# Interleaving the second pair of merged-row transposes with the start of the second block's output-projection stream on the tensor engine

A Trainium2 kernel in raw Bass, reviewed for correctness before it was run.

## The reference

~~~python
import jax, jax.numpy as jnp
from jax import lax
import numpy as np
D_MODEL = 1024
BATCH = 1
SEQ = 256
DEPTH = 1
D_MIX = D_MODEL
D_CONV = D_MIX // 2
D_RET = D_MIX - D_CONV
N_RET_HEADS = 4
RET_HEAD_DIM = D_RET // N_RET_HEADS
CONV_WIDTH = 31
CHUNK = 128
D_FF = ((8 * D_MODEL // 3 + 255) // 256) * 256
D_PLE = 256
ROPE_BASE = 10000.0
EPS = 1e-6
D_IN = 2 * D_CONV + 4 * D_RET
def rmsnorm(x, w):
    xf = x.astype(jnp.float32)
    y = xf * lax.rsqrt(jnp.mean(xf * xf, axis=-1, keepdims=True) + EPS)
    return (y * w.astype(jnp.float32)).astype(x.dtype)
def layernorm(x, w, b):
    xf = x.astype(jnp.float32)
    mu = jnp.mean(xf, axis=-1, keepdims=True)
    var = jnp.mean(jnp.square(xf - mu), axis=-1, keepdims=True)
    y = (xf - mu) * lax.rsqrt(var + EPS)
    return (y * w.astype(jnp.float32) + b.astype(jnp.float32)).astype(x.dtype)
def rotary(t, pos):
    half = t.shape[-1] // 2
    freqs = ROPE_BASE ** (-jnp.arange(half, dtype=jnp.float32) / half)
    ang = pos[:, None] * freqs[None, :]
    cos = jnp.cos(ang)[None, :, None, :]
    sin = jnp.sin(ang)[None, :, None, :]
    t1, t2 = t[..., :half], t[..., half:]
    return jnp.concatenate([t1 * cos - t2 * sin, t1 * sin + t2 * cos], axis=-1)
def conformer_conv(u_a, u_b, dw_w, dw_b, ln_w, ln_b):
    u = u_a * jax.nn.sigmoid(u_b)
    y = lax.conv_general_dilated(
        u, dw_w[:, None, :].astype(u.dtype), window_strides=(1,),
        padding=[(CONV_WIDTH - 1, 0)],
        dimension_numbers=("NWC", "WIO", "NWC"),
        feature_group_count=D_CONV)
    y = y + dw_b
    y = layernorm(y, ln_w, ln_b)
    return jax.nn.silu(y)
def chunkwise_retention(q, k, v):
    b, s, h, dh = q.shape
    nc = s // CHUNK
    log_g = jnp.log(1.0 - 2.0 ** (-5.0 - jnp.arange(h, dtype=jnp.float32)))
    idx = jnp.arange(CHUNK, dtype=jnp.float32)
    rel = idx[:, None] - idx[None, :]
    decay_in = jnp.where(rel >= 0, jnp.exp(log_g[:, None, None] * jnp.maximum(rel, 0.0)), 0.0)
    q_decay = jnp.exp(log_g[:, None] * (idx + 1.0))[None, :, :, None]
    k_decay = jnp.exp(log_g[:, None] * (CHUNK - 1.0 - idx))[None, :, :, None]
    chunk_decay = jnp.exp(log_g * CHUNK)[None, :, None, None]
    def to_chunks(t):
        return t.reshape(b, nc, CHUNK, h, dh).transpose(1, 0, 3, 2, 4)
    def step(state, qkv):
        qc, kc, vc = qkv
        scores = jnp.einsum("bhid,bhjd->bhij", qc, kc) * decay_in[None]
        inner = jnp.einsum("bhij,bhjd->bhid", scores, vc)
        cross = jnp.einsum("bhid,bhde->bhie", qc, state) * q_decay
        new_state = state * chunk_decay + jnp.einsum("bhjd,bhje->bhde", kc * k_decay, vc)
        return new_state, inner + cross
    state0 = jnp.zeros((b, h, dh, dh), jnp.float32)
    _, out = lax.scan(step, state0, (to_chunks(q), to_chunks(k), to_chunks(v)))
    return out.transpose(1, 0, 3, 2, 4).reshape(b, s, h, dh)
def retention_group(hq, hk, hv, hg):
    b, s, _ = hq.shape
    shp = (b, s, N_RET_HEADS, RET_HEAD_DIM)
    pos = jnp.arange(s, dtype=jnp.float32)
    q = rotary(hq.reshape(shp).astype(jnp.float32), pos)
    k = rotary(hk.reshape(shp).astype(jnp.float32), pos) * (RET_HEAD_DIM ** -0.5)
    v = hv.reshape(shp).astype(jnp.float32)
    o = chunkwise_retention(q, k, v)
    o = o * lax.rsqrt(jnp.mean(o * o, axis=-1, keepdims=True) + EPS)
    o = o.reshape(b, s, D_RET).astype(hg.dtype)
    return jax.nn.silu(hg) * o
def first_inputs(seed: int = 0) -> dict:
    key = jax.random.key(seed)
    ks = jax.random.split(key, 20)
    f32 = jnp.float32
    def nrm(k, shape, scale):
        return jax.random.normal(k, shape, f32) * scale
    def gain(k, shape):
        return 1.0 + 0.01 * jax.random.normal(k, shape, f32)
    L = DEPTH
    return {
        "x": nrm(ks[0], (BATCH, SEQ, D_MODEL), 1.0),
        "p": nrm(ks[1], (DEPTH, BATCH, SEQ, D_PLE), 1.0),
        "mix_pre_norm": gain(ks[2], (L, D_MODEL)),
        "w_in": nrm(ks[3], (L, D_MODEL, D_IN), D_MODEL ** -0.5),
        "conv_dw_w": nrm(ks[4], (L, CONV_WIDTH, D_CONV), CONV_WIDTH ** -0.5),
        "conv_dw_b": nrm(ks[5], (L, D_CONV), 0.01),
        "conv_ln_w": gain(ks[6], (L, D_CONV)),
        "conv_ln_b": nrm(ks[7], (L, D_CONV), 0.01),
        "w_out": nrm(ks[8], (L, D_MIX, D_MODEL), D_MIX ** -0.5),
        "mix_post_norm": gain(ks[9], (L, D_MODEL)),
        "ffn_pre_norm": gain(ks[10], (L, D_MODEL)),
        "w_ffn_gate": nrm(ks[11], (L, D_MODEL, D_FF), D_MODEL ** -0.5),
        "w_ffn_up": nrm(ks[12], (L, D_MODEL, D_FF), D_MODEL ** -0.5),
        "w_ffn_down": nrm(ks[13], (L, D_FF, D_MODEL), D_FF ** -0.5),
        "ffn_post_norm": gain(ks[14], (L, D_MODEL)),
        "w_ple_gate": nrm(ks[15], (L, D_MODEL, D_MODEL), D_MODEL ** -0.5),
        "w_ple_proj": nrm(ks[16], (L, D_PLE, D_MODEL), D_PLE ** -0.5),
        "ple_post_norm": gain(ks[17], (L, D_MODEL)),
    }
def first_block(x, p, mix_pre_norm, w_in, conv_dw_w, conv_dw_b, conv_ln_w, conv_ln_b,
              w_out, mix_post_norm, ffn_pre_norm, w_ffn_gate, w_ffn_up, w_ffn_down,
              ffn_post_norm, w_ple_gate, w_ple_proj, ple_post_norm):
    for i in range(DEPTH):
        h = rmsnorm(x, mix_pre_norm[i])
        u = h @ w_in[i]
        c0, c1 = D_CONV, 2 * D_CONV
        u_a, u_b = u[..., :c0], u[..., c0:c1]
        hq = u[..., c1:c1 + D_RET]
        hk = u[..., c1 + D_RET:c1 + 2 * D_RET]
        hv = u[..., c1 + 2 * D_RET:c1 + 3 * D_RET]
        hg = u[..., c1 + 3 * D_RET:]
        y_conv = conformer_conv(u_a, u_b, conv_dw_w[i], conv_dw_b[i], conv_ln_w[i], conv_ln_b[i])
        y_ret = retention_group(hq, hk, hv, hg)
        y = jnp.concatenate([y_conv, y_ret], axis=-1) @ w_out[i]
        x = x + rmsnorm(y, mix_post_norm[i])
        h = rmsnorm(x, ffn_pre_norm[i])
        f = (jax.nn.silu(h @ w_ffn_gate[i]) * (h @ w_ffn_up[i])) @ w_ffn_down[i]
        x = x + rmsnorm(f, ffn_post_norm[i])
        e = jax.nn.sigmoid(x @ w_ple_gate[i]) * (p[i].astype(x.dtype) @ w_ple_proj[i])
        x = x + rmsnorm(e, ple_post_norm[i])
    return x
GRID_W = 64
MEM_LEN = 256
HG_HEADS = 8
HG_DIM = 128
HG_WIDTH = HG_HEADS * HG_DIM
HG_CHUNK = 64
NA_HEADS = 8
NA_DIM = 64
NA_WIDTH = NA_HEADS * NA_DIM
NA_KH = 8
NA_KW = 16
CA_HEADS = 4
CA_DIM = 128
CA_WIDTH = CA_HEADS * CA_DIM
N_BRANCH = 3
D_FF_2 = 2816
CONV_W = 3
F_FLOOR = 1e-12
MASK_NEG = -1e30
IN_SIZES = (HG_WIDTH,) * 5 + (NA_WIDTH,) * 3 + (CA_WIDTH,) + (D_MODEL,) * N_BRANCH
IN_COLS = sum(IN_SIZES)
def rmsnorm_2(x, g):
    xf = x.astype(jnp.float32)
    y = xf * lax.rsqrt(jnp.mean(xf * xf, axis=-1, keepdims=True) + EPS)
    return (y * g.astype(jnp.float32)).astype(x.dtype)
def to_heads(a, n):
    b, t, w = a.shape
    return a.reshape(b, t, n, w // n).transpose(0, 2, 1, 3)
def split_cols(a):
    return jnp.split(a, np.cumsum(IN_SIZES)[:-1].tolist(), axis=-1)
def gla_chunk_scan(q, k, v, log_f):
    b, h, t, dk = q.shape
    dv = v.shape[-1]
    n = t // HG_CHUNK
    def chunks(a):
        return jnp.moveaxis(a.reshape(b, h, n, HG_CHUNK, a.shape[-1]), 2, 0)
    tri = jnp.tril(jnp.ones((HG_CHUNK, HG_CHUNK), dtype=bool))[:, :, None]
    def step(S, inp):
        qc, kc, vc, gc = inp
        cum = jnp.cumsum(gc, axis=2)
        diff = cum[:, :, :, None, :] - cum[:, :, None, :, :]
        decay = jnp.where(tri, jnp.exp(jnp.where(tri, diff, 0.0)), 0.0)
        scores = jnp.einsum('bhtk,bhsk,bhtsk->bhts', qc, kc, decay)
        o = jnp.einsum('bhts,bhsv->bhtv', scores, vc) + jnp.einsum('bhtk,bhkv->bhtv', qc * jnp.exp(cum), S)
        last = cum[:, :, -1:, :]
        S = jnp.exp(last[:, :, 0, :, None]) * S + jnp.einsum('bhsk,bhsv->bhkv', kc * jnp.exp(last - cum), vc)
        return S, o
    S0 = jnp.zeros((b, h, dk, dv), q.dtype)
    _, o = lax.scan(step, S0, (chunks(q), chunks(k), chunks(v), chunks(log_f)))
    return jnp.moveaxis(o, 0, 2).reshape(b, h, t, dv)
def hgrn2_branch(zq, zi, zf_fwd, zf_bwd, zg, lb, gnorm, w_o):
    f32 = jnp.float32
    dt = zq.dtype
    b, t = zq.shape[:2]
    q = to_heads(jax.nn.silu(zq.astype(f32)) * HG_DIM ** -0.5, HG_HEADS)
    v = to_heads(zi.astype(f32), HG_HEADS)
    def one_direction(zf, lb_d, reverse):
        zf = zf.astype(f32)
        f = lb_d + (1.0 - lb_d) * jax.nn.sigmoid(zf)
        log_f = jnp.log(jnp.maximum(f, F_FLOOR))
        k = (1.0 - lb_d) * jax.nn.sigmoid(-zf)
        ins = (q, to_heads(k, HG_HEADS), v, to_heads(log_f, HG_HEADS))
        if reverse:
            ins = tuple(jnp.flip(a, axis=2) for a in ins)
            return jnp.flip(gla_chunk_scan(*ins), axis=2)
        return gla_chunk_scan(*ins)
    o = one_direction(zf_fwd, lb[0], False) + one_direction(zf_bwd, lb[1], True)
    o = rmsnorm_2(o.transpose(0, 2, 1, 3), gnorm)
    gate = jax.nn.silu(zg.astype(f32)).reshape(o.shape)
    o = (o * gate).reshape(b, t, HG_WIDTH).astype(dt)
    return o @ w_o
def neighbourhood_attention(zq, zk, zv, rpb, w_o):
    b, t, _ = zq.shape
    rows = t // GRID_W
    kh = min(NA_KH, rows)
    r = np.arange(rows)
    row_idx = np.clip(r - kh // 2, 0, rows - kh)[:, None] + np.arange(kh)[None, :]
    c = np.arange(GRID_W)
    col_start = np.clip(c - NA_KW // 2, 0, GRID_W - NA_KW)
    col_mask = (c[None, :] >= col_start[:, None]) & (c[None, :] < col_start[:, None] + NA_KW)
    dr = row_idx - r[:, None] + (NA_KH - 1)
    dc = np.clip(c[None, :] - c[:, None], -(NA_KW - 1), NA_KW - 1) + (NA_KW - 1)
    bias = rpb[:, dr[:, None, :, None], dc[None, :, None, :]]
    def grid(a):
        return a.reshape(b, rows, GRID_W, NA_HEADS, NA_DIM)
    q = grid(zq) * NA_DIM ** -0.5
    k = grid(zk)[:, row_idx]
    v = grid(zv)[:, row_idx]
    s = jnp.einsum('brqhd,brkwhd->bhrqkw', q, k).astype(jnp.float32) + bias.astype(jnp.float32)
    s = jnp.where(col_mask[:, None, :], s, MASK_NEG)
    p = jax.nn.softmax(s.reshape(b, NA_HEADS, rows, GRID_W, kh * GRID_W), axis=-1)
    p = p.reshape(s.shape).astype(zv.dtype)
    o = jnp.einsum('bhrqkw,brkwhd->brqhd', p, v).reshape(b, t, NA_WIDTH)
    return o @ w_o
def memory_cross_attention(zq, mem_n, w_kv, w_o):
    b, t, _ = zq.shape
    m = mem_n.shape[1]
    q = zq.reshape(b, t, CA_HEADS, CA_DIM) * CA_DIM ** -0.5
    kv = (mem_n @ w_kv).reshape(b, m, 2, CA_HEADS, CA_DIM)
    s = jnp.einsum('bthd,bmhd->bhtm', q, kv[:, :, 0]).astype(jnp.float32)
    p = jax.nn.softmax(s, axis=-1).astype(zq.dtype)
    o = jnp.einsum('bhtm,bmhd->bthd', p, kv[:, :, 1]).reshape(b, t, CA_WIDTH)
    return o @ w_o
def conv_ffn(h, w_up, conv_w, conv_b, w_down):
    t = h.shape[1]
    u = h @ w_up
    up = jnp.pad(u, ((0, 0), (CONV_W // 2, CONV_W // 2), (0, 0)))
    u = sum(up[:, j:j + t] * conv_w[j] for j in range(CONV_W)) + conv_b
    a, g = jnp.split(u, 2, axis=-1)
    return (jax.nn.gelu(a) * g) @ w_down
def second_inputs(seed: int = 0) -> dict:
    key = jax.random.key(seed)
    ks = jax.random.split(key, 19)
    def nrm(k, shape, scale):
        return jax.random.normal(k, shape, jnp.float32) * scale
    return {
        'x': nrm(ks[0], (BATCH, SEQ, D_MODEL), 1.0),
        'mem': nrm(ks[1], (BATCH, MEM_LEN, D_MODEL), 1.0),
        'norm_mix': 1.0 + nrm(ks[2], (DEPTH, D_MODEL), 0.02),
        'w_in': nrm(ks[3], (DEPTH, D_MODEL, IN_COLS), D_MODEL ** -0.5),
        'hg_lb_logits': nrm(ks[4], (DEPTH, 2, HG_WIDTH), 1.0),
        'hg_gnorm': 1.0 + nrm(ks[5], (DEPTH, HG_DIM), 0.02),
        'w_hg_o': nrm(ks[6], (DEPTH, HG_WIDTH, D_MODEL), HG_WIDTH ** -0.5),
        'na_rpb': nrm(ks[7], (DEPTH, NA_HEADS, 2 * NA_KH - 1, 2 * NA_KW - 1), 0.1),
        'w_na_o': nrm(ks[8], (DEPTH, NA_WIDTH, D_MODEL), NA_WIDTH ** -0.5),
        'mem_norm': 1.0 + nrm(ks[9], (D_MODEL,), 0.02),
        'w_mem_kv': nrm(ks[10], (DEPTH, D_MODEL, 2 * CA_WIDTH), D_MODEL ** -0.5),
        'w_ca_o': nrm(ks[11], (DEPTH, CA_WIDTH, D_MODEL), CA_WIDTH ** -0.5),
        'w_out': nrm(ks[12], (DEPTH, D_MODEL, D_MODEL), D_MODEL ** -0.5),
        'norm_ffn': 1.0 + nrm(ks[13], (DEPTH, D_MODEL), 0.02),
        'w_up': nrm(ks[14], (DEPTH, D_MODEL, 2 * D_FF_2), D_MODEL ** -0.5),
        'conv_w': nrm(ks[15], (DEPTH, CONV_W, 2 * D_FF_2), CONV_W ** -0.5),
        'conv_b': nrm(ks[16], (DEPTH, 2 * D_FF_2), 0.01),
        'w_down': nrm(ks[17], (DEPTH, D_FF_2, D_MODEL), D_FF_2 ** -0.5),
        'norm_final': 1.0 + nrm(ks[18], (D_MODEL,), 0.02),
    }
def second_block(x, mem, norm_mix, w_in, hg_lb_logits, hg_gnorm, w_hg_o, na_rpb, w_na_o, mem_norm,
              w_mem_kv, w_ca_o, w_out, norm_ffn, w_up, conv_w, conv_b, w_down, norm_final):
    p_lb = jax.nn.softmax(hg_lb_logits.astype(jnp.float32), axis=0)
    lower_bounds = jnp.clip(jnp.cumsum(p_lb, axis=0) - p_lb[0], 0.0, 1.0)
    mem_n = rmsnorm_2(mem, mem_norm)
    for l in range(DEPTH):
        h = rmsnorm_2(x, norm_mix[l])
        (hq, hi, hff, hfb, hg, nq, nk, nv, cq, g_hg, g_na, g_ca) = split_cols(h @ w_in[l])
        y_hg = hgrn2_branch(hq, hi, hff, hfb, hg, lower_bounds[l], hg_gnorm[l], w_hg_o[l])
        y_na = neighbourhood_attention(nq, nk, nv, na_rpb[l], w_na_o[l])
        y_ca = memory_cross_attention(cq, mem_n, w_mem_kv[l], w_ca_o[l])
        merged = jax.nn.sigmoid(g_hg) * y_hg + jax.nn.sigmoid(g_na) * y_na + jax.nn.sigmoid(g_ca) * y_ca
        x = x + merged @ w_out[l]
        x = x + conv_ffn(rmsnorm_2(x, norm_ffn[l]), w_up[l], conv_w[l], conv_b[l], w_down[l])
    return rmsnorm_2(x, norm_final)
def setup_inputs(seed=0):
    out = dict(first_inputs(seed))
    for name, value in second_inputs(seed + 1).items():
        if name != "x":
            out[name + "_2"] = value
    return out
def reference(
    x, p, mix_pre_norm, w_in, conv_dw_w, conv_dw_b, conv_ln_w, conv_ln_b, w_out, mix_post_norm,
    ffn_pre_norm, w_ffn_gate, w_ffn_up, w_ffn_down, ffn_post_norm, w_ple_gate, w_ple_proj,
    ple_post_norm, mem_2, norm_mix_2, w_in_2, hg_lb_logits_2, hg_gnorm_2, w_hg_o_2, na_rpb_2,
    w_na_o_2, mem_norm_2, w_mem_kv_2, w_ca_o_2, w_out_2, norm_ffn_2, w_up_2, conv_w_2, conv_b_2,
    w_down_2, norm_final_2,
):
    x = first_block(
        x, p, mix_pre_norm, w_in, conv_dw_w, conv_dw_b, conv_ln_w, conv_ln_b, w_out,
        mix_post_norm, ffn_pre_norm, w_ffn_gate, w_ffn_up, w_ffn_down, ffn_post_norm,
        w_ple_gate, w_ple_proj, ple_post_norm,
    )
    return second_block(
        x, mem_2, norm_mix_2, w_in_2, hg_lb_logits_2, hg_gnorm_2, w_hg_o_2, na_rpb_2, w_na_o_2,
        mem_norm_2, w_mem_kv_2, w_ca_o_2, w_out_2, norm_ffn_2, w_up_2, conv_w_2, conv_b_2,
        w_down_2, norm_final_2,
    )
_drawn_inputs = setup_inputs
def setup_inputs(seed=0):
    import zlib
    import numpy as np
    out = dict(_drawn_inputs(seed))
    spreads = {}
    factors = {'mix_pre_norm': 4.206,
     'conv_dw_b': 4.367,
     'conv_ln_w': 7.924,
     'conv_ln_b': 8.0,
     'mix_post_norm': 7.139,
     'ffn_pre_norm': 7.204,
     'ffn_post_norm': 8.0,
     'ple_post_norm': 27.666,
     'norm_mix_2': 8.0,
     'hg_gnorm_2': 8.0,
     'na_rpb_2': 33.574,
     'mem_norm_2': 21.428,
     'norm_ffn_2': 19.438,
     'conv_b_2': 39.753,
     'norm_final_2': 21.562}
    for name, (base, spread) in spreads.items():
        noise = np.random.default_rng([zlib.crc32(name.encode()), seed]).standard_normal(out[name].shape)
        drawn = base * np.exp(spread * noise) if base else spread * noise
        out[name] = __import__('jax').numpy.asarray(drawn.astype(out[name].dtype))
    for name, factor in factors.items():
        out[name] = (out[name] * factor).astype(out[name].dtype)
    return out
~~~

## The kernel before

This version passed the check below.

Parts that the change does not touch are left out, as marked.

~~~python
from contextlib import ExitStack
import numpy as np
import concourse.bass as bass
from concourse import mybir
P = 128
D = 1024
S = 256
KT = D // P
DC = 512
DFF = 2816
FT = DFF // P
CW = 31
PACKED = (1, 2, 3)
TAPS = 4
PACKS = 8
UW = TAPS * (PACKS - 1) + S
EPS = 1e-6
HG = 8
NA = 8
CA = 4
RET = 4
RAW = 3
UNITS = 4
UB = 8
SBUF_WORDS = 52912
ARENA_KIB = 84
PJ = 3
ALU = mybir.AluOpType
ACT = mybir.ActivationFunctionType
# ... lines 30 to 32 left out
AX = mybir.AxisListType
STAGES = [
# ... lines 35 to 51 left out
FILLS = [(name, j, nb, who) for name, first, n, nb, who in STAGES for j in range(first, first + n)]
RING = [n for n, f in enumerate(FILLS) if f[3] != "acc"]
INDEX = {(name, j): n for n, (name, j, _, _) in enumerate(FILLS)}
MERGES = ("hg", "ca", "na")
ROW_BANKS = {"g": (0, 1), "o": (PJ - 1, PJ)}
MERGED_BANKS = (PJ + 1, PJ + 2, 0, 1)
WIDE = ("ff", "up")
WIDE_FILLS = [(name, j) for name, j, _, _ in FILLS if name in WIDE]
WIDE_BANKS = ((6, 7), (0, 1))
SUM_BANKS = (PJ, 2)
# ... lines 62 to 79 left out
FIRST_BLOCK = [sum(f[2] for f in FILLS[:n]) for n in range(len(FILLS) + 1)]
NBLOCKS = FIRST_BLOCK[-1]
NSLOTS = NBLOCKS // 16
NUNITS = NBLOCKS // UB
_ENDS = sorted({FIRST_BLOCK[n + 1] for n in range(len(FILLS)) if FIRST_BLOCK[n + 1]} | {UB * (u + 1) for u in range(NUNITS)})
STEP = {end: n + 1 for n, end in enumerate(_ENDS)}
# ... lines 86 to 89 left out
_BUSY = [(INDEX[("hi", 0)], INDEX[("cq", 1)])]
_DVE_ONLY = [(INDEX[("conv", 0)], INDEX[("wout", 0)]),
# ... lines 92 to 94 left out
_POOL_ONLY = [(INDEX[("ghg", 0)], INDEX[("ghg", 0)]),
# ... lines 96 to 105 left out
LO_ENGINE = [_lo_engine(u) for u in range(NUNITS)]
STATS = [("ln_mean", 0), ("ln_var", 1)]
STAT = {name: n for n, (name, _) in enumerate(STATS)}
ROOTS = [name for name, _ in STATS if name != "ln_mean"]
SQ_BEFORE = {name: sum(c for _, c in STATS[:n]) for n, (name, _) in enumerate(STATS)}
VEC_SIZES = [("dw_w", 4 * CW), ("dw_b", 4), ("ln_w", 4), ("ln_b", 4), ("lb", 16), ("gnorm", 1),
             ("dw_p", len(PACKED) * 4 * PACKS), ("conv_w", 3 * 44), ("conv_b", 44)]
VEC = {}
for _n, _c in VEC_SIZES:
    VEC[_n] = sum(c for n, c in VEC_SIZES[:len(VEC)])
NVEC = sum(c for _, c in VEC_SIZES)
GAINS = ("mix_pre", "mem", "mix_post", "ffn_pre", "ffn_post", "ple_post", "mix2", "ffn2", "final")
TOKEN_NORMS = [("mix_pre", 0), ("mix_pre", 1), ("mem", 0), ("mem", 1),
# ... lines 119 to 121 left out
NORM = {key: n for n, key in enumerate(TOKEN_NORMS)}
SUMS = ("wout", "down", "ple", "wout2", "down2")
NORMED = ("first", "mem", "wout", "ple", "wout2")
TURNS = ("first", "mem", "wout", "down", "ple", "merged", "wout2")
HALVED = ("wout2", "down2")
CONST = {"ident": 0, "m512": P, "m128": 2 * P, "eye": 3 * P, "mask": 3 * P + 32}
NPARAM = 3 * P + 32
LEVELS = [1, 2, 4, 8, 16, 32, 64]
MASKED = 5
NCONST = NPARAM + MASKED * 32
# ... lines 132 to 141 left out
def program(nc, x_tok, mem_tok, pt, wstream, wproj, vecs, gains, consts, rope_tab, decay_tab, rpb, out, toep, uconv):
    ctx = ExitStack()
    with ctx:
        def sb(name, shape):
            return ctx.enter_context(nc.sbuf_tensor(name, [P] + shape, F32))
        def sem(name):
            return ctx.enter_context(nc.semaphore(name))
        base = nc.sbuf_base
        fence = sb("fence", [SBUF_WORDS])
        top = [(base + 31) // 32 * 32]
        def place(name, shape, dt=F32, offset=None):
            size = int(np.prod(shape)) * 4
            if offset is None:
                offset = top[0]
                top[0] += (size + 31) // 32 * 32
# ... lines 157 to 159 left out
        w_lo = place("w_lo", [UNITS, UB, P], R32)
        h_both = place("h", [KT, 2, S], R32)
        h = h_both[:].rearrange("p k b s -> p b k s")
        arena = (top[0] + 127) // 128 * 128
        top[0] = arena + 1024 * ARENA_KIB
        raw = place("raw", [RAW, 16, P])
        x = place("x", [2, D])
        y = place("y", [KT, S])
        sq = place("sq", [KT, S])
        vec = place("vec", [NVEC])
        con = place("con", [NCONST])
# ... lines 171 to 197 left out
        rope = at(49, "rope", 2, S)
        mem_n = at(51, "mem_n", 2, KT, S, dt=R32)
        u4 = at(51, "u4", len(PACKED) * 4, UW)
        w_conv = at(67, "w_conv", len(PACKED), 4 * PACKS, 32)
        mem = at(25, "mem", 2, D)
        mix = at(35, "mix", 2, KT, S, dt=R32)
        ff = at(0, "ff", 2, FT, S, dt=R32)
        w_ple = at(9, "w_ple", 2, D)
# ... lines 206 to 224 left out
        hg_sq = at(24, "hg_sq", HG, S)
        merged = at(24, "merged", 2, D)
        o_hg_s = at(32, "o_hg_s", 2, HG, S, dt=R32)
        merged_s = at(32, "merged_s", 2, KT, S, dt=R32)
        probs = at(48, "probs", 2, 2 * S)
        probs_t = at(52, "probs_t", 2, 2 * S)
# ... lines 231 to 240 left out
        ring = ctx.enter_context(nc.psum_tensor("ring", [P, PJ + 1, 2, S], F32))
        pj = [ring[:, i] for i in range(PJ)]
        st = ring[:, PJ].rearrange("p a s -> p (a s)")
        acc = ctx.enter_context(nc.psum_tensor("acc", [P, 2, D], F32))
# ... lines 245 to 333 left out
        p_ready = sem("p_ready")
        turned = sem("turned")
        pt_ready = sem("pt_ready")
        scored = sem("scored")
# ... lines 338 to 374 left out
        def turned_part(name, k):
            first, second = divmod(k, 2)
            return (second, first) if name == "merged" else (first, second)
        def row_banks(name, j):
            return [flat(ring[:, b]) for b in filled_banks(fi(name, j))]
        def turned_h(name, k, part):
            tt, q = turned_part(name, k)
            whole = {"mem": mem_n, "merged": merged_s}.get(name, h)
            return whole[:, part, 4 * q:4 * q + 4, tt * P:tt * P + P]
        def turned_bank(name, k):
# ... lines 385 to 394 left out
        SC_RET, SC_RO = 0, RET
        SC_LEVEL = 2 * RET
        SC_CROSS = SC_LEVEL + 1 + len(LEVELS)
        SC_HGO = SC_CROSS + 4
# ... lines 399 to 403 left out
        SIDE_FILLS = [(name, j) for name, j, _, _ in FILLS if name in ("hi", "hg", "nq", "nk", "nv", "cq")]
        LEVEL_AFTER = {1: 0, 3: 1, 5: 2, 7: 3, 9: 4, 11: 5, 12: 6}
        DIAGONAL_AFTER, CROSS_AFTER = 0, 13
        HEADS = [("ca", i) for i in range(CA)] + [("na", i) for i in range(NA)]
        NHEADS = len(HEADS)
        MERGE_UNIT = first_unit("ghg")
        MERGE_SLOTS = (end_unit("ona", 1) - MERGE_UNIT) // 2
        ENDS_AT = {((FIRST_BLOCK[n + 1]) // UB - MERGE_UNIT) // 2 - 1: (name, j) for n, (name, j, nb, _) in enumerate(FILLS)
                   if nb and name[1:] in MERGES}
        TURN_SLOT = MERGE_SLOTS - 2
# ... lines 414 to 552 left out
        def _(act):
            A = nc.scalar.activation
# ... lines 555 to 614 left out
            def wait_fill(name, j, behind=True):
# ... lines 616 to 621 left out
                if behind:
                    feed(behind_target(n))
            def copy_fill(name, j, dst, func=None, view=None):
                wait_fill(name, j)
                src = bank(name, j)[:]
                if func is None:
                    nc.scalar.copy(dst, src).then_inc(freed["act"], 1)
                else:
# ... lines 630 to 836 left out
            def att_turn(a):
                act.wait_ge(turned, a + 1)
                if a >= 2:
                    act.wait_ge(pv_done, a - 1)
# ... lines 841 to 857 left out
            for s in range(MERGE_SLOTS):
# ... lines 859 to 861 left out
                if s == TURN_SLOT + 1:
                    turned_hi("merged", 0)
                    turned_hi("merged", 1)
                name, j = ENDS_AT.get(s, ("", 0))
                if name[:1] == "g":
# ... lines 867 to 871 left out
                att_slot(s)
            turned_hi("merged", 2)
            turned_hi("merged", 3)
            prime(ACT.Sqrt)
            feed(end_unit("wout2"))
# ... lines 877 to 915 left out
        def _(dve):
            V = nc.vector
# ... lines 918 to 981 left out
            def half_eps(stage):
                h = HALVED.index(stage)
                dve.wait_ge(part_ready, h + 1)
                V.tensor_scalar(part[:, h, 1:2], part[:, h, 0:1], EPS, None, ALU.add).then_inc(part_eps, 1)
            def turned_lo(stage, k):
                dve.wait_ge(t_hi, 4 * TURNS.index(stage) + k + 1)
# ... lines 988 to 1022 left out
            def taps(count):
                for _ in range(count):
                    left = [j for j in range(4) if tap_of[j] < CW and j < tiles_in[0]]
                    if left:
                        tap(min(left, key=lambda j: (tap_of[j], j)))
            dve.wait_ge(pad_ready, 1)
            for j in range(4):
# ... lines 1030 to 1183 left out
            for j in range(4):
# ... lines 1185 to 1187 left out
                q_scaled.append(link(V.tensor_scalar(q_s[:, 2 * j:2 * j + 2], q_s[:, 2 * j:2 * j + 2],
                                                     float(P) ** -0.5, None, ALU.mult)))
            k_scaled = []
            for d, (stage, f, k, q) in enumerate((("hff", f_f, k_f, q_f), ("hfb", f_b, k_b, q_b))):
                for j in range(4):
# ... lines 1193 to 1199 left out
                    for t in (2 * j, 2 * j + 1):
                        c = d * 8 + t
                        scaled = link(V.tensor_scalar(k[:, t], k[:, t], lb[:, 5, c:c + 1], None, ALU.mult))
                    k_scaled.append(scaled)
                    after(last)
                    last = link(V.tensor_scalar(f[:, two], f[:, two], 1e-12, None, ALU.max))
                    if d:
                        after(k_scaled[4 + j])
# ... lines 1208 to 1223 left out
            def grow(i):
# ... lines 1225 to 1230 left out
                ba, bb_ = halves(f_b)
                bc = lambda t: t[:, :, 0:1].to_broadcast([P, nb, b])
                qf, qb, kf, kb = halves(q_f)[1], halves(q_b)[0], halves(k_f)[0], halves(k_b)[1]
                V.tensor_tensor(qf, qf, bc(fa), ALU.mult)
# ... lines 1235 to 1266 left out
            def att_logits(a):
# ... lines 1268 to 1271 left out
                if a >= 2:
                    dve.wait_ge(turned, a - 1)
                if HEADS[a][0] == "na":
                    for t in range(2):
                        d0 = (3 - 2 * t - 1) * 64
                        rows = lambda v: v.rearrange("p (r c) -> p r c", c=64)
                        n = link(V.scalar_tensor_tensor(out=rows(probs[:, par, t * S:t * S + S]),
                                                        in0=rows(sc[par][:, t * S:t * S + S]), scalar=64.0 ** -0.5,
# ... lines 1280 to 1286 left out
                after(n)
                V.tensor_scalar(soft[:, par, 0], soft[:, par, 0], scale, None, ALU.mult).then_inc(logits_ready, 1)
            def att_norm(a):
                par = a % 2
                dve.wait_ge(exp_ready, a + 1)
                after(link(V.reciprocal(soft[:, par, 2], soft[:, par, 1])))
                for t in range(2):
                    ins = V.tensor_scalar(probs[:, par, t * S:t * S + S], probs[:, par, t * S:t * S + S],
                                          soft[:, par, 2, t:t + 1], None, ALU.mult)
                ins.then_inc(p_ready, 1)
            def att_lo(a):
# ... lines 1298 to 1305 left out
            def merge_products(kind, j):
# ... lines 1307 to 1310 left out
                for tt, src in enumerate(row_banks("o" + kind, j)):
                    dst = merged if kind == "hg" else q_tok
                    if kind == "na":
                        after(added["ca", j, tt])
# ... lines 1315 to 1321 left out
                for tt in range(2):
                    if tt:
                        wait_read(dve, "o" + kind, j)
                    else:
                        after(products[0])
                    ins = V.tensor_tensor(merged[:, tt, c], merged[:, tt, c], q_tok[:, tt, c], ALU.add)
                    if kind == "na":
                        ins.then_inc(merge_full, 1)
                    else:
                        added[kind, j, tt] = link(ins)
            for s in range(MERGE_SLOTS):
# ... lines 1333 to 1335 left out
                if s == TURN_SLOT + 1:
                    turned_lo("merged", 0)
                    turned_lo("merged", 1)
                name, j = ENDS_AT.get(s, ("", 0))
                if name[:1] == "o":
# ... lines 1341 to 1343 left out
                if 2 <= s < NHEADS + 2:
                    att_lo(s - 2)
            turned_lo("merged", 2)
            turned_lo("merged", 3)
            feed(end_unit("wout2"))
            wait_gain("ffn2")
# ... lines 1350 to 1408 left out
            dve.wait_ge(scaled_near, 1)
            V.tensor_scalar(y_tok[:, 1, near], y_tok[:, 1, near], sums[:, 2, n:n + 1], None, ALU.mult
                            ).then_inc(out_ready, 1)
        @block.tensor
        def _(pe):
            mm = nc.tensor.matmul
            at_block = [0]
            PASSES = ((0, 0), (0, 1), (1, 0))
# ... lines 1417 to 1428 left out
            def open_fill(name, j):
# ... lines 1430 to 1436 left out
                return wide(name, j) if name in WIDE else bank(name, j)
            def tile_out(dst, src, kts=KT, ready=None, turn=0):
                for n in range(kts):
                    kt = (n + turn) % kts
                    w = take()
                    if ready is not None:
                        ready(n)
                    for i, (a, b) in enumerate(PASSES):
                        last = mm(dst, w[a], src[:, b, kt], start=n == 0 and i == 0, stop=n == kts - 1 and i == 2)
                    step(last, at_block[0])
            def first_pair(name, j, stage):
                b = open_fill(name, j)
                for i in range(2):
                    u = at_block[0] // UB
                    at_block[0] += UB
                    for n, (w, part_of) in enumerate(((w_hi, 0), (w_lo, 0), (w_hi, 1))):
                        if n == 0:
                            pe.wait_ge(hi_ready, u + 1)
                        if n == 1:
                            pe.wait_ge(lo_ready[LO_ENGINE[u]], lo_count(u, LO_ENGINE[u]))
                        for kt in range(KT):
                            if i == 0 and n == 0 and kt % 4 == 0:
                                pe.wait_ge(t_hi, 4 * TURNS.index(stage) + 3 + kt // 4)
                            if i == 0 and n == 2 and kt % 4 == 0:
                                wait_turned(stage, 2 + kt // 4)
                            last = mm(b[:, i], w[:, u % UNITS, kt], h[:, part_of, kt], start=n == 0 and kt == 0,
                                      stop=n == 2 and kt == KT - 1)
                    step(last, at_block[0])
            def wide_pair(name, j, ready=None):
                b = open_fill(name, j)
                for i in range(2):
# ... lines 1468 to 1470 left out
                    pe.wait_ge(hi_ready, u + 1)
                    for kt in range(KT):
                        if i == 0 and j == 0 and ready is not None:
                            ready(kt)
                        mm(both, w_hi[:, u % UNITS, kt], h_both[:, kt].rearrange("p a s -> p (a s)"),
                           start=kt == 0, stop=False)
                    pe.wait_ge(lo_ready[LO_ENGINE[u]], lo_count(u, LO_ENGINE[u]))
                    for kt in range(KT):
                        last = mm(b[:, i, 0], w_lo[:, u % UNITS, kt], h[:, 0, kt], start=False, stop=kt == KT - 1)
                    step(last, at_block[0])
            def split_pair(name, stage, turns):
                b = open_fill(name, 0)
                first = at_block[0] // UB
                for tt in range(2):
                    c = slice(tt * P, tt * P + P)
                    for half in range(2):
                        if tt == 0 and half == 1:
                            turns()
                        wait_turned(stage, 2 * tt + half)
                        for i in range(2):
                            u = first + i
                            if tt == 0 and half == 0:
                                pe.wait_ge(hi_ready, u + 1)
                            for kt in range(4 * half, 4 * half + 4):
                                mm(b[:, i, :, c], w_hi[:, u % UNITS, kt], h_both[:, kt, :, c],
                                   start=tt == 0 and kt == 0, stop=False)
                for i in range(2):
                    u = first + i
                    pe.wait_ge(lo_ready[LO_ENGINE[u]], lo_count(u, LO_ENGINE[u]))
                    for kt in range(KT):
                        last = mm(b[:, i, 0], w_lo[:, u % UNITS, kt], h[:, 0, kt], start=False, stop=kt == KT - 1)
                    at_block[0] += UB
                    step(last, at_block[0])
            def pair(name, j, src, kts=KT, ready=None, turn=0):
                b = open_fill(name, j)
                tile_out(b[:, 0], src, kts, ready if j == 0 else None, turn)
                tile_out(b[:, 1], src, kts, None, turn)
            def token_pair(name, j, src, between=None):
                b = open_fill(name, j)
                start = at_block[0]
                ws = [take(2) for _ in range(KT)]
                for tt in range(2):
                    for kt in range(KT):
                        if between is not None and (tt, kt) in between:
                            between[tt, kt]()
                        for i, (wa, xa) in enumerate(PASSES):
                            last = mm(b[:, tt], src[:, xa, kt, tt * P:tt * P + P], ws[kt][wa],
                                      start=kt == 0 and i == 0, stop=kt == KT - 1 and i == 2)
                        if tt == 1:
                            step(last, start + 2 * kt + 2)
            def wait_turned(name, k):
                pe.wait_ge(freed["dve"], freed_count(fi(name + "_x", k), "dve"))
            def h_turned(name):
                def ready(kt):
                    if kt % 4 == 0:
                        wait_turned(name, 2 + kt // 4)
                return ready
            def turn(name, k, src):
                b = flat(open_fill(name + "_x", k))
                tt, q = turned_part(name, k)
                if name in NORMED:
                    pe.wait_ge(t_full, 4 * NORMED.index(name) + k + 1)
                elif name == "merged":
                    pe.wait_ge(merge_full, k + 1)
                else:
                    pe.wait_ge(x_ready, 2 * SUMS.index(name) + tt + 1)
                for c in range(4):
                    t = (4 * q + c) * P
                    last = nc.tensor.transpose(b[:, c * P:c * P + P], src[:, tt, t:t + P], mat("ident"))
                last.then_inc(t_turned, 1)
            def stream(name, src, kts, ready, head=0, tail=4, ahead_of=None):
                first = first_unit(name)
                assert at_block[0] == UB * first
                order = [(i, (tt,)) for tt in range(2) for i in range(head)]
                order += [(i, (0, 1)) for i in range(head, kts - tail)]
                order += [(i, (0,)) for i in range(kts - tail, kts)]
                last_units = range(kts - 3 if name in HALVED else kts, kts)
                order += [(i, (1,)) for i in range(kts - tail, kts) if i not in last_units]
                for place_in_order, (i, tts) in enumerate(order):
                    if ahead_of is not None and place_in_order in ahead_of:
                        for k in ahead_of[place_in_order][1]:
                            turn(ahead_of[place_in_order][0], k, x)
                    u = first + i
                    if 0 in tts:
                        pe.wait_ge(lo_ready[LO_ENGINE[u]], lo_count(u, LO_ENGINE[u]))
                    for tt in tts:
                        ready(i, tt)
                        for p, (a, b) in enumerate(((0, 0), (0, 1), (1, 0))):
                            w = (w_hi, w_lo)[a]
                            for g in range(2):
                                last = mm(acc[:, tt, 512 * g:512 * g + 512], src(b, i, tt),
                                          w[:, u % UNITS, 4 * g:4 * g + 4].rearrange("p a b -> p (a b)"),
                                          start=i == 0 and p == 0, stop=i == kts - 1 and p == 2)
                        if tt == 0 and i == kts - 1:
                            last.then_inc(acc_done, 1)
                    if 1 in tts:
                        at_block[0] += UB
                        step(last, at_block[0])
                for g in range(2):
                    for i in last_units:
                        u = first + i
                        for p, (a, b) in enumerate(((0, 0), (0, 1), (1, 0))):
                            w = (w_hi, w_lo)[a]
                            last = mm(acc[:, 1, 512 * g:512 * g + 512], src(b, i, 1),
                                      w[:, u % UNITS, 4 * g:4 * g + 4].rearrange("p a b -> p (a b)"),
                                      start=False, stop=i == kts - 1 and p == 2)
                        if g:
                            at_block[0] += UB
                            step(last, at_block[0])
                    if g == 0 and name in HALVED:
                        last.then_inc(acc_half, 1)
            def wait_stat(name):
                if STAT[name]:
                    pe.wait_ge(stat_read, STAT[name])
            def warm(n, where):
                for _ in range(4 * n):
                    mm(where, mat("ident"), mat("ident"), start=True, stop=True)
            pe.wait_ge(ones_ready, 1)
            pe.wait_ge(load_gain["mix_pre"], 16)
            for half in range(2):
                last = mm(sc[half][:], rstd[0:1, 0:P], pre_row[0:1, 512 * half:512 * half + 512], start=True, stop=True)
            last.then_inc(pre_spread, 1)
            pe.wait_ge(load_ident, 16)
            warm(1, sc[2][:, 0:P])
            for k in range(4):
                turn("first", k, y_tok)
            first_pair("conv", 0, "first")
            pe.wait_ge(load_params, 32)
            for j in range(1, 4):
                pair("conv", j, h)
            for j in range(4):
                pair("qk", j, h)
            def conv_packed(i, t):
                for m in range(PACKS):
                    for g in range(4):
                        last = mm(sc[t][32 * g:32 * g + 32, 0:S], w_conv[:, i, g * PACKS + m],
                                  u4[:, 4 * i + g, TAPS * m:TAPS * m + S], start=m == 0, stop=m == PACKS - 1)
                last.then_inc(packed_conv, 1)
            token_pair("v", 0, h)
            pe.wait_ge(w_conv_ready, len(PACKED))
            pe.wait_ge(conv_loaded, 16 * TAPS)
            for i, t in enumerate(PACKED):
                conv_packed(i, t)
            turn("mem", 0, y_tok)
            token_pair("v", 1, h)
            turn("mem", 1, y_tok)
            pe.wait_ge(packed_out, len(PACKED))
            pe.wait_ge(conv_ready, 1)
# ... lines 1619 to 1628 left out
            last.then_inc(stat_done, 1)
            turn("mem", 2, y_tok)
            pe.wait_ge(rope_ready, 2)
            for hd in range(RET):
# ... lines 1633 to 1636 left out
            tile_out(fill[:, 0], h)
            turn("mem", 3, y_tok)
            tile_out(fill[:, 1], h)
            for hd in range(RET):
# ... lines 1641 to 1659 left out
            def wout_ready(i, tt):
                if tt == 0 and i == 0:
                    pe.wait_ge(ret_full, RET)
                if tt == 0 and i % 2 == 0:
                    pe.wait_ge(mix_ready, i // 2 + 1)
            stream("wout", lambda b, i, tt: mix[:, b, i, tt * P:tt * P + P], KT, wout_ready)
            def proj(k):
                b = flat(open_fill("proj", k))
# ... lines 1668 to 1673 left out
            proj(0)
            turn("wout", 0, y_tok)
            turn("wout", 1, y_tok)
            proj(1)
            proj(2)
            turn("wout", 2, y_tok)
            turn("wout", 3, y_tok)
            proj(3)
            for j in range(22):
                wide_pair("ff", j, h_turned("wout"))
            def ff_kt(first, wide_name):
                def ready(i, tt):
                    if i == 0 and tt == 1:
                        wait_summed(pe, wide_name, 20)
                    if tt == 0:
                        pe.wait_ge(ff_ready, first + i + 1)
                return ready
            def ff_part(b, i, tt):
                return ff[:, b, i, tt * P:tt * P + P]
            def h_part(b, i, tt):
                return h[:, b, i, tt * P:tt * P + P]
            def ple_ready(i, tt):
                if i % 4 == 0:
                    wait_turned("down", 2 * tt + i // 4)
            stream("down", ff_part, FT, ff_kt(0, "ff"), ahead_of={FT - 4 + 7: ("down", (0, 1))})
            stream("ple", h_part, KT, ple_ready, head=4, tail=2, ahead_of={3: ("down", (2, 3))})
            def turns_of(tt):
                def turns():
                    turn("ple", 2 * tt, y_tok)
                    turn("ple", 2 * tt + 1, y_tok)
                return turns
            token_pair("memv", 0, mem_n)
# ... lines 1706 to 1822 left out
            def att_transpose(a):
# ... lines 1824 to 1826 left out
                for jt in range(2):
                    for t in range(2):
                        last = nc.tensor.transpose(sc[2][:, jt * S + t * P:jt * S + t * P + P],
                                                   probs[:, a % 2, t * S + jt * P:t * S + jt * P + P],
                                                   mat("ident"))
                last.then_inc(turned, 1)
            def att_values(a):
                kind, i = HEADS[a]
# ... lines 1835 to 1837 left out
                    pe.wait_ge(pt_ready, a + 1)
                    pe.wait_ge(att_ready, CA + i // 2)
                    for jt in range(2):
                        for lo in (0, 64):
                            c = (i - 1) * 64 + lo
                            last = mm(sc[3][lo:lo + 64, 0:S], v_na[:, jt, c:c + 64],
                                      probs_t[:, lo // 64, jt * S:jt * S + S], start=jt == 0, stop=jt == 1)
                            if jt == 1:
                                last.then_inc(pv_done, 1)
                    return
                pe.wait_ge(pt_ready, a + 1)
                if i:
                    pe.wait_ge(att_ready, i)
                v = mem_v[:, :, i * P:(i + 1) * P]
                for jt in range(2):
                    last = mm(sc[3][:, 0:S], v[:, jt], probs_t[:, a % 2, jt * S:jt * S + S],
                              start=jt == 0, stop=jt == 1)
                last.then_inc(pv_done, 1)
            def att_slot(i):
                if i < NHEADS:
                    att_scores(i)
                if 1 <= i <= NHEADS:
                    att_transpose(i - 1)
                if 2 <= i < NHEADS + 2:
                    att_values(i - 2)
            def merge_rows(name, j, src, kts, ready=None):
                banks = row_banks(name, j)
                open_fill(name, j)
                for kt in range(kts):
                    u, c = at_block[0] // UB, 4 * (kt % 2)
                    if c == 0:
                        pe.wait_ge(lo_ready[LO_ENGINE[u]], lo_count(u, LO_ENGINE[u]))
                    if ready is not None:
                        ready(kt)
                    for tt in range(2):
                        for part, w in ((0, w_hi), (0, w_lo), (1, w_hi)):
                            last = mm(banks[tt], src[:, part, kt, tt * P:tt * P + P],
                                      w[:, u % UNITS, c:c + 4].rearrange("p a b -> p (a b)"),
                                      start=kt == 0 and part == 0 and w is w_hi, stop=kt == kts - 1 and part == 1)
                    if c:
                        at_block[0] += UB
                        step(last, at_block[0])
                    if kt % 4 == 3:
                        s = (at_block[0] // UB - MERGE_UNIT) // 2 - 1
                        if s == TURN_SLOT:
                            turn("merged", 0, merged)
                            turn("merged", 1, merged)
                        att_slot(s)
            pe.wait_ge(hg_root, 1)
            for j in range(2):
                merge_rows("ghg", j, h, KT)
                merge_rows("ohg", j, o_hg_s, KT, lambda kt: pe.wait_ge(hg_split, kt // 2 + 1))
            for j in range(2):
                merge_rows("gca", j, h, KT)
                pe.wait_ge(att_ready, 4)
                merge_rows("oca", j, o_ca, 4)
            for j in range(2):
                merge_rows("gna", j, h, KT)
                pe.wait_ge(att_ready, 8)
                merge_rows("ona", j, o_na, 4)
            turn("merged", 2, merged)
            turn("merged", 3, merged)
            def merged_kt(i, tt):
                if i % 4 == 0:
                    wait_turned("merged", 2 * (i // 4) + tt)
            stream("wout2", lambda b, i, tt: merged_s[:, b, i, tt * P:tt * P + P], KT, merged_kt)
            def far_turns():
                turn("wout2", 2, y_tok)
                turn("wout2", 3, y_tok)
            turn("wout2", 0, y_tok)
            turn("wout2", 1, y_tok)
            warm(1, st[:, 0:P])
            split_pair("up", "wout2", far_turns)
            for j in range(1, 22):
                wide_pair("up", j)
            stream("down2", ff_part, FT, ff_kt(FT, "up"))
def host_layout(inputs):
    f = np.float32
    def blocks(w, cols):
        k = w.shape[0] // P
        return [[w[kt * P:(kt + 1) * P, m * P:(m + 1) * P] for kt in range(k)] for m in cols]
    def token_blocks(w, pairs):
        k = w.shape[0] // P
        return [[w[kt * P:(kt + 1) * P, m * P:(m + 1) * P] for kt in range(k) for m in (2 * q, 2 * q + 1)]
                for q in pairs]
    def quarter_rows(w, first):
        return [[w[kt * P:(kt + 1) * P, m * P:(m + 1) * P] for m in range(first, first + 4)] for kt in range(w.shape[0] // P)]
    def row_blocks(w, turn=0):
        k = w.shape[0] // P
        return [[w[kt * P:(kt + 1) * P, m * P:(m + 1) * P] for m in range(8)] for kt in [(n + turn) % k for n in range(k)]]
    def vecs(a, tiles):
        return np.asarray(a, f).reshape(-1, tiles, P).transpose(2, 0, 1).reshape(P, -1)
    g = {k: np.asarray(v) for k, v in inputs.items()}
    w_in, w_in2 = g["w_in"][0], g["w_in_2"][0]
    stream = []
    def add(*tiles):
        for t in tiles:
            stream.extend(t)
    a = blocks(w_in, range(24))
    for j in range(4):
        add(a[j], a[4 + j])
    add(*a[8:16], *token_blocks(w_in, (8, 9)), *a[20:24])
    w_kv = g["w_mem_kv_2"][0]
    add(*blocks(w_kv, range(4)))
    add(*row_blocks(g["w_out"][0]))
    gate, up = blocks(g["w_ffn_gate"][0], range(FT)), blocks(g["w_ffn_up"][0], range(FT))
    for j in range(FT):
        add(gate[j], up[j])
    add(*row_blocks(g["w_ffn_down"][0]))
    add(*row_blocks(g["w_ple_gate"][0]))
    add(*token_blocks(w_kv, (2, 3)))
    b = blocks(w_in2, range(80))
    add(*b[0:8], *b[16:32], *token_blocks(w_in2, range(4, 8)), *b[32:40], *b[40:48],
        *token_blocks(w_in2, (24, 25)), *b[52:56])
    for base, w in ((56, g["w_hg_o_2"][0]), (72, g["w_ca_o_2"][0]), (64, g["w_na_o_2"][0])):
        for j in range(2):
            add(*quarter_rows(w_in2, base + 4 * j), *quarter_rows(w, 4 * j))
    add(*row_blocks(g["w_out_2"][0]))
    u = blocks(g["w_up_2"][0], range(2 * FT))
    for j in range(FT):
        add(u[j], u[FT + j])
    add(*row_blocks(g["w_down_2"][0]))
    assert len(stream) == NBLOCKS, (len(stream), NBLOCKS)
    wstream = np.empty((NSLOTS, P, 16, P), f)
    for n, blk in enumerate(stream):
        wstream[n // 16, :, n % 16] = blk
    def packs(w):
# ... lines 1965 to 1973 left out
    con.append(np.tile(np.eye(32, dtype=f), (4, 1)))
    for b_ in LEVELS[:MASKED]:
        row, colm = idx[:, None] % 32, idx[None, :32]
        con.append(((row // (2 * b_) == colm // (2 * b_)) & (row // b_ != colm // b_)).astype(f))
    con = np.concatenate(con, axis=1)
    half = P // 2
    freqs = (10000.0 ** (-np.arange(half, dtype=f) / half)).astype(f)
    ang = (np.arange(S, dtype=f)[None, :] * freqs[:, None]).astype(f).astype(np.float64)
    cos, sin = np.cos(ang).astype(f), np.sin(ang).astype(f)
    rope = np.stack([np.concatenate([cos, cos]), np.concatenate([sin, -sin])], axis=1)
    decay = np.zeros((P, RET, 384), np.float64)
    rel = (np.arange(S)[None, :] - idx[:, None]).astype(np.float64)
    for hd in range(RET):
        lg = np.float64(np.log(f(1.0 - 2.0 ** (-5.0 - hd))))
# ... lines 1988 to 2005 left out
def kernel(**inputs):
# ... lines 2007 to 2010 left out
    args = {k: nc.dram_tensor(k, v.shape, F32, kind="ExternalInput").ap() for k, v in arrays.items()}
    out = nc.dram_tensor("out_t", (P, 2, D), F32, kind="ExternalOutput").ap()
    toep = nc.dram_tensor("toep", (NA * 15, P), F32, kind="Internal").ap()
    uconv = nc.dram_tensor("uconv", (len(PACKED) * P, CW + 1 + S), F32, kind="Internal").ap()
# ... lines 2015 to 2019 left out
~~~

## The change

The tensor engine used to transpose all four quarters of `merged` before starting the `wout2` projection, so it sat idle until the last merge sums came from the vector engine. The first four contraction tiles of the projection need only quarters 0 and 1. The change therefore starts `wout2` on those tiles and issues the transposes of quarters 2 and 3 after two weight units, through the existing `ahead_of` hook of `stream`. A new `turned` argument tells the hook which buffer to transpose, with `x` kept as the default for the earlier callers.

~~~diff
--- before.py
+++ after.py
@@ -1537,9 +1537,9 @@
                 for c in range(4):
                     t = (4 * q + c) * P
                     last = nc.tensor.transpose(b[:, c * P:c * P + P], src[:, tt, t:t + P], mat("ident"))
                 last.then_inc(t_turned, 1)
-            def stream(name, src, kts, ready, head=0, tail=4, ahead_of=None):
+            def stream(name, src, kts, ready, head=0, tail=4, ahead_of=None, turned=x):
                 first = first_unit(name)
                 assert at_block[0] == UB * first
                 order = [(i, (tt,)) for tt in range(2) for i in range(head)]
                 order += [(i, (0, 1)) for i in range(head, kts - tail)]
@@ -1548,9 +1548,9 @@
                 order += [(i, (1,)) for i in range(kts - tail, kts) if i not in last_units]
                 for place_in_order, (i, tts) in enumerate(order):
                     if ahead_of is not None and place_in_order in ahead_of:
                         for k in ahead_of[place_in_order][1]:
-                            turn(ahead_of[place_in_order][0], k, x)
+                            turn(ahead_of[place_in_order][0], k, turned)
                     u = first + i
                     if 0 in tts:
                         pe.wait_ge(lo_ready[LO_ENGINE[u]], lo_count(u, LO_ENGINE[u]))
                     for tt in tts:
@@ -1894,14 +1894,13 @@
             for j in range(2):
                 merge_rows("gna", j, h, KT)
                 pe.wait_ge(att_ready, 8)
                 merge_rows("ona", j, o_na, 4)
-            turn("merged", 2, merged)
-            turn("merged", 3, merged)
             def merged_kt(i, tt):
                 if i % 4 == 0:
                     wait_turned("merged", 2 * (i // 4) + tt)
-            stream("wout2", lambda b, i, tt: merged_s[:, b, i, tt * P:tt * P + P], KT, merged_kt)
+            stream("wout2", lambda b, i, tt: merged_s[:, b, i, tt * P:tt * P + P], KT, merged_kt,
+                   ahead_of={2: ("merged", (2, 3))}, turned=merged)
             def far_turns():
                 turn("wout2", 2, y_tok)
                 turn("wout2", 3, y_tok)
             turn("wout2", 0, y_tok)
~~~

## The check

The check is the build for the chip, then a run in the instruction-level simulator with its race detector on. The run must end, and the outputs must be finite and agree with the reference within bounds. The ways it can end:

A. it passes
B. a data race: two accesses to the same memory (SBUF, PSUM or DRAM) that nothing orders, a PSUM bank conflict among them
C. a semaphore race: a wait that different increments can meet, or an increment or clear that is not ordered with a wait and can change what the wait sees
D. deadlock or hang: instructions wait on each other for ever, whether the build finds the cycle, the simulator stops, or the run times out
E. NaN or inf turns up in an output or on the way
F. wrong values: finite, but they differ from the reference by more than the check allows
G. a read of memory that was never written or still holds another tile's data, or an access out of bounds
H. the build refuses the kernel: no space, an operand or instruction that the hardware rules do not allow, or a check of the builder such as low-precision accumulation
I. the chip stops the program with an error

## The review, before the run

**Order of the stream.** For `wout2`, `kts=8`, `head=0`, `tail=4`, and `last_units` is 5..7. The order is (0..3, both halves), (4..7, half 0), (4, half 1), then 5..7 of half 1 by column group. Place 2 is therefore ahead of unit 2.

**Data dependence: safe.** `turned_part` swaps for `merged`, so k=0,1 are q=0 for tt=0,1, and k=2,3 are q=1. Tiles 0..3 need k=0,1. Tiles 4..7 need k=2,3, and `merged_kt` waits for those at places 4 and 8. All four waits come before their first use of `merged_s`.

**Source of the late turns: safe.** `pe.wait_ge(merge_full, k + 1)` asks for 3 and 4, which are the two `na`, j=1 sums. `turned=merged` passes the right tensor, and the `down` callers keep `x`.

**Banks of the late turns: safe.** `MERGED_BANKS` is (4, 5, 0, 1), so k=2,3 go to ring banks 0 and 1, last used by `gna` 1. The open accumulation is in `acc`, so these transposes touch no `has_written` bits there. The `down` stream already interleaves turns in this way.

**Weight supply: doubtful.** ACT and DVE call `feed(end_unit("wout2"))` only after `turned_hi`/`turned_lo` of 2 and 3. PE now consumes wout2 units 0 and 1 before issuing those turns, so both units must be split inside the slot loop.
- There are 20 slots of two units each, and `UNITS = 4`.
- A feed running two units ahead at slot 19 reaches relative unit 42, exactly the two units needed. It needs only slot 18 consumed.
- The choice of place 2 fits that. If the hidden feed target stops at 40, the kernel deadlocks.

**Banks of the early turns: least trusted.** Quarters 0 and 1 are transposed into banks 4 and 5.
- `ring` takes four banks and `acc` the other four, so bank 4 is `acc[:, 0, 0:512]` and bank 5 is `acc[:, 0, 512:1024]`. The wait for the (6, 7) wide fill before `tt == 1` in `ff_kt` agrees with this map.
- The first step of `wout2`, i=0 and tt=0, calls `ready(0, 0)`, which is `wait_turned("merged", 0)`. It then writes both g=0 (bank 4) and g=1 (bank 5).
- Bank 5 still holds quarter 1. ACT reads it in `turned_hi("merged", 1)` and DVE in `turned_lo("merged", 1)`.
- The wait for quarter 1 comes only at tt=1, after all six half-0 matmuls have been issued.

**What ordered this before.** Turns 2 and 3 stood ahead of the stream and waited for `merge_full` 3 and 4. DVE raises those in `merge_products("na", 1)`, which follows `turned_lo("merged", 1)` in its in-order program. `turned_lo` itself waits on `t_hi`, so ACT was covered too. Moving the turns to place 2 puts these waits after the bank 5 write.

**Other possible orderings.**
- `att_ready` 8 and the `ona` 1 bank waits refer to earlier DVE work.
- `lo_ready` for wout2 unit 0 helps only if DVE makes that unit after `turned_lo` 1. A feed at the top of the slot makes it before, and Pool gives no such order.
- The `freed["dve"]` count for `merged_x` 0 would cover quarter 1 only if the hidden fill list places `ona` 1 ahead of it. The issue order on PE and DVE suggests otherwise.

The 24 `ona` matmuls probably give DVE enough time in practice, so values may come out right. Elapsed time is not an order, though. The Trainium skill's PSUM page says a TensorE write and another engine's read of one bank must be kept apart by a semaphore.

**Numerics, shapes and PE semaphore counts.** Unchanged. `t_turned` still rises in k order and `at_block` is not moved by turns.

Chances: A 27%, B 51%, C 2%, D 15%, E 1%, F 2%, G 1%, H 1%, I 0%.

Forecast: B

## The result

The version failed with a data race.

~~~text
PsumBankConflict: PSUM bank conflict (core 0): PE WRITE(acc) and the earlier DVE READ(acc) both use PSUM bank 5, partitions 0-31, and nothing orders them: the earlier instruction is DVE instruction #558 and engine PE is only synchronized with DVE instructions through #557. Two engines may not access one 2048-byte PSUM bank within the same 32-partition quadrant at the same time, reads included and whether or not their bytes overlap (here partitions 0-127 on DVE and 0-127 on PE): the bank is one single-ported RAM per partition and the hardware does not arbitrate. On trn2 the NEFF runs to completion and NRT reports TRAINIUM_NC_ERROR_TYPE_PSUM_COLLISION (NRT_EXEC_COMPLETED_WITH_ERR, code 1004), a colliding read can return corrupted data and a colliding Activation or DVE write is mostly dropped; measured for every pairing of a PE write, an Activation read or write and a DVE read or write in one block, clean across quadrants and across banks. Order the two with a semaphore wait, or put them on different banks. (neuron-cc's scheduler fences such pairs, in a pass concourse does not run; Tile serializes the accesses to each PSUM bank.)
Prior Instruction I-3472 : DVE TensorTensor wait:S[t_hi]>=22 out=[dt.float32r@merged_s_113_set+2176:[[4096, 128], [256, 4], [1, 128]]] in=[dt.float32@acc_set+512:[[2048, 128], [1, 512]], dt.float32@merged_s_113_set+128:[[4096, 128], [256, 4], [1, 128]]] op=AluOpType.subtract  update:S[freed_dve]++1
Current Instruction I-9056 :  PE Matmult out=[dt.float32@acc_set+512:[[2048, 128], [1, 512]]] in=[dt.float32r@w_hi_49_set+2560:[[4096, 128], [1, 512]], dt.float32r@merged_s_113_set:[[4096, 128], [1, 128]]] start_tensor_calc=True stop_tensor_calc=False tile_size=(128, 128) tile_position=(0, 0) 
~~~

## The repair

A later version passed the same check. Against the failing version:

~~~diff
--- before.py
+++ after.py
@@ -1891,19 +1891,19 @@
                 merge_rows("gca", j, h, KT)
                 pe.wait_ge(att_ready, 4)
                 merge_rows("oca", j, o_ca, 4)
             for j in range(2):
                 merge_rows("gna", j, h, KT)
                 pe.wait_ge(att_ready, 8)
                 merge_rows("ona", j, o_na, 4)
             def merged_kt(i, tt):
                 if i % 4 == 0:
-                    wait_turned("merged", 2 * (i // 4) + tt)
+                    wait_turned("merged", 2 * (i // 4) + 1)
             stream("wout2", lambda b, i, tt: merged_s[:, b, i, tt * P:tt * P + P], KT, merged_kt,
                    ahead_of={2: ("merged", (2, 3))}, turned=merged)
             def far_turns():
                 turn("wout2", 2, y_tok)
                 turn("wout2", 3, y_tok)
             turn("wout2", 0, y_tok)
             turn("wout2", 1, y_tok)
             warm(1, st[:, 0:P])
             split_pair("up", "wout2", far_turns)
~~~

## Why

**The two instructions.** The message gives enough offsets to place both.
- The DVE instruction waits for `S[t_hi]>=22`. In `turned_lo` the wait is `4 * TURNS.index(stage) + k + 1`, and "merged" has index 5 in `TURNS`, so k = 1. It is in `turned_lo("merged", 1)`.
- Its output is `merged_s+2176`, which is 2048 + 128: the low part, from tile 0 on, token half 1. One input is `acc+512`, 512 columns wide, so bank 5 holds transposed quarter 1.
- The PE instruction has `start_tensor_calc=True`, source `merged_s` at offset 0 and output `acc+512`. In `stream` that is i = 0, p = 0, tt = 0, g = 1, the first `wout2` matmul into bank 5. The weight offset 2560 = 2·1024 + 512 also has blocks 4 to 7, so g = 1.

**Why nothing orders them.** `MERGED_BANKS = (PJ+1, PJ+2, 0, 1)` with `PJ = 3` puts quarters 0 and 1 in banks 4 and 5. Those are `acc[:, 0, 0:512]` and `acc[:, 0, 512:1024]`, the output of token half 0.

At i = 0, tt = 0 the stream calls `ready(i, tt)`, which is `wait_turned("merged", 2 * (i // 4) + tt)` with k = 0. That wait matches the data that half 0 reads from `merged_s`. It does not match the banks that half 0 writes: `for g in range(2)` writes 4 and 5 at once. The k = 1 wait comes at tt = 1, after six matmuls.

The message says PE is synchronized with DVE through #557 and the read is #558. This agrees with the k = 0 wait ending just before quarter 1's read, though the lines that number the instructions are not shown.

**What ordered it before.** `turn("merged", 2, merged)` and `turn("merged", 3, merged)` stood before the stream and wait for `merge_full` 3 and 4. DVE raises those in `merge_products` for "na", j = 1. In the last slot that follows `turned_lo("merged", 1)` in DVE's program. Moving the turns to place 2 moved those waits behind the bank 5 write. The removed lines had been the only cover, and `merged_kt` was left as it was.

**The repair.** One line changes: `wait_turned("merged", 2 * (i // 4) + 1)`. At i = 0, tt = 0 PE now waits for quarter 1's release, which DVE's read itself raises (`update:S[freed_dve]++1`). DVE works in order, so quarter 0 is covered as well. `turned_lo` waits on `t_hi`, so ACT's work on quarter 1 in `turned_hi` should be covered too.

This cures the fault. Read and write touch the same 512 columns, so the missing order was an overwrite hazard as well as a bank conflict, and the new wait removes both.

At i = 4 the same expression makes half 0 wait for k = 3 instead of k = 2. Quarters 2 and 3 lie in banks 0 and 1, which the matmuls of `stream` do not write, so that part has no role in this fault. A wait strengthened only at i = 0 should suffice (not run).

The `turned` argument, the hook line in `stream` and `ahead_of={2: ("merged", (2, 3))}` stay in the passing version. They are sound once the wait is right, and the weight feed does not block at place 2.

**Not settled.** The failing run stopped at the conflict, so it shows no output values. It shows a missing order with the DVE read first. It does not show whether the two overlapped in time. No timing is shown, so the gain from the change is unknown.

## On a chip

Yes, when the matmul meets or precedes the read: the Trainium skill's page "PSUM — Partial Sum Buffer" reports that a TensorE write overlapping a VectorE read in one bank and quadrant raises `PSUM_COLLISION` (status 1004), with mostly wrong data for the reader. The code adds a second harm, since an early matmul would overwrite quarter 1 before DVE derives the low part of `merged_s` from it. Whether the timing on a chip would make them meet is not shown.

## The review in hindsight

The forecast was right, and the message matches the named place: bank 5, DVE's read in `turned_lo("merged", 1)`, PE's half-0 write at i = 0.

The deciding step was to set the output of one stream step against the argument of its wait: "It then writes both g=0 (bank 4) and g=1 (bank 5)", while the call is `wait_turned("merged", 0)`. The review had already found the data dependence safe and still asked which banks the step overwrites. It then traced what the deleted lines had supplied, the `merge_full` waits behind `turned_lo("merged", 1)` in DVE's program. That showed why the earlier version passed.

The second suspicion, that weight feeding might stop at relative unit 40 and deadlock, was left open because the feed targets are among the lines left out. The repaired version keeps the turns at place 2 and passes, so that suspicion is closed. No real flaw needs naming.

## What to carry to other kernels

When a step moves later in an engine's program, list every wait it carried and ask which later accesses relied on it, including accesses unrelated to its own data. A wait before a matmul must cover the other engines' last reads and writes of every PSUM bank the matmul writes, as well as the operands it reads; here the first step of one token half read quarter 0 but wrote the banks of quarters 0 and 1. Work guards out by bank and quadrant with real bank numbers, since tensor names and tile indices can hide the sharing.
